# A change to a kernel

A Trainium2 kernel in Tile. Each change is traced through the code before it is run; then its result is given, and at the end why.

## The inputs

From the reference program:

~~~python
D_MODEL = 1024
BATCH = 1
SEQ = 512
DEPTH = 1
N_MEM = 256
GDN_HEADS = 8
GDN_DK = 128
GDN_DV = 128
GDN_KW = GDN_HEADS * GDN_DK
GDN_VW = GDN_HEADS * GDN_DV
SHORT_CONV = 4
CHUNK = 64
CONV_CH = D_MODEL
CONV_WIDTH = 31
XATTN_HEADS = 4
XATTN_HD = D_MODEL // XATTN_HEADS
D_FF = 2816
QKV_W = 2 * GDN_KW + GDN_VW
IN_SIZES = (QKV_W, GDN_VW, GDN_HEADS, GDN_HEADS, 2 * CONV_CH, 2 * D_MODEL)
IN_WIDTH = QKV_W + GDN_VW + 2 * GDN_HEADS + 2 * CONV_CH + 2 * D_MODEL
DN_ALPHA = (2 * DEPTH) ** 0.25
DN_BETA = (8 * DEPTH) ** -0.25
LN_EPS = 1e-5
RMS_EPS = 1e-6
kernel_name = "hybrid_gdn_conformer_deepnorm_block"
_first_inputs = setup_inputs
_narrow_inputs = setup_inputs
~~~

The reference program's inputs, by name, type and shape:

~~~text
x: float32 [1, 512, 1024]
mem: float32 [1, 256, 1024]
ffn1_wg: float32 [1, 1024, 2816]
ffn1_wu: float32 [1, 1024, 2816]
ffn1_wd: float32 [1, 2816, 1024]
ln1_g: float32 [1, 1024]
ln1_b: float32 [1, 1024]
w_in: float32 [1, 1024, 8208]
gdn_conv_qkv: float32 [1, 4, 3072]
gdn_a_log: float32 [1, 8]
gdn_dt_bias: float32 [1, 8]
gdn_norm_g: float32 [1, 128]
w_gdn_out: float32 [1, 1024, 1024]
conv_dw_w: float32 [1, 31, 1024]
conv_dw_b: float32 [1, 1024]
conv_ln_g: float32 [1, 1024]
conv_ln_b: float32 [1, 1024]
w_conv_out: float32 [1, 1024, 1024]
b_conv_out: float32 [1, 1024]
w_mix_out: float32 [1, 1024, 1024]
ln2_g: float32 [1, 1024]
ln2_b: float32 [1, 1024]
w_xq: float32 [1, 1024, 1024]
w_xkv: float32 [1, 1024, 2048]
w_xo: float32 [1, 1024, 1024]
ln3_g: float32 [1, 1024]
ln3_b: float32 [1, 1024]
ffn2_wg: float32 [1, 1024, 2816]
ffn2_wu: float32 [1, 1024, 2816]
ffn2_wd: float32 [1, 2816, 1024]
ln4_g: float32 [1, 1024]
ln4_b: float32 [1, 1024]
~~~

## The kernel

This version passes the check below. Parts that the changes do not touch are left out, as marked.

~~~python
from contextlib import ExitStack, contextmanager
import numpy as np
import concourse.bass as bass
import concourse.tile as tile
from concourse import mybir
F32 = mybir.dt.float32
F32R = mybir.dt.float32r
AF = mybir.ActivationFunctionType
ALU = mybir.AluOpType
AX = mybir.AxisListType
PSUM = bass.MemoryType.PSUM
DRAM = bass.MemoryType.DRAM
P = 128
SEQ = 512
D = 1024
KT = D // P
NT = SEQ // P
DFF = 2816
FT = DFF // P
TH = SEQ // 2
NMEM = 256
HEADS = 8
XH = 4
CW = 31
PAD = CW - 1
CPAGE = 544
NCHK = SEQ // P
LATE = 20000
PACE = dict(k=(6.6, 1.6, 4.6, 2.8), i=(37.5, 2, 3, 2, 2.3, 2, 2.5), b=(7.8, 1.25), s=(3.2, 2.1, 2.2, 1.8, 2.4, 2.1, 2.2, 1.5, 1.5, 3), q=(8, 5.5), v=(7.2,))
SLIP = 0
PAIRS = (2, 1)
GLU = 8 - sum(PAIRS)
WB = 4
BANKS = dict(prep=2, inv=1, scan=1)
LN_EPS = 1e-5
RMS_EPS = 1e-6
ALPHA = 2.0 ** 0.25
C_SC = 0
C_DW = C_SC + 96
C_DWB = C_DW + 8 * CW
C_BCO = C_DWB + 8
C_CLG = C_BCO + 8
C_CLB = C_CLG + 8
C_GNG = C_CLB + 8
C_ALOG = C_GNG + 1
C_DTB = C_ALOG + 8
NPAR = C_DTB + 8
K_ID, K_U, K_V, K_ONE, K_M16 = [i * P for i in range(5)]
NCON = 5 * P
def bc(ap, shape):
    return ap.broadcast_to(shape)
def paced(steps, waits):
    for _, w in zip(steps, waits, strict=True):
        yield w
class Agenda:
    def __init__(self):
        self.now, self.jobs = 0, []
    def start(self, chain):
        self._go([self.now, chain])
    def _go(self, job):
        w = next(job[1], None)
        if w is not None:
            job[0] += w
            self.jobs.append(job)
    def step(self):
        due = [j for j in self.jobs if j[0] <= self.now]
        for j in sorted(due, key=lambda j: j[0]):
            self.jobs.remove(j)
            j[0] = max(j[0], self.now - SLIP)
            self._go(j)
    def finish(self):
        while self.jobs:
            self.now = max(self.now, min(j[0] for j in self.jobs))
            self.step()
class Weights:
    def __init__(self, kn, seq, depth):
        self.kn, self.seq, self.n, self.depth = kn, seq, len(seq), depth
        self.made, self.pos, self.tiles, self.places = 0, 0, {}, {}
        self.limit = self.n
    def _make(self):
        kn, i = self.kn, self.made
        nc = kn.nc
        w = kn.wp.tile([P, 1024], F32, name=f"w{i}", tag="w", bufs=3)
        pool, th, tl, bufs, page = self.places.pop(i, (kn.wp, "wh", "wl", WB, 1024))
        step = page if i else 512
        for j in range(0, 1024, 1024 if i else 512):
            s = slice(j, j + (1024 if i else 512))
            kn.in_order(nc.sync.dma_start(w[:, s], kn.a["wall"][self.seq[i], :, s]))
        parts = []
        for j in range(0, 1024, step):
            if j % page == 0:
                ph = pool.tile([P, page], F32R, name=f"wh{i}_{j}", tag=th, bufs=bufs)
                pl = pool.tile([P, page], F32R, name=f"wl{i}_{j}", tag=tl, bufs=bufs)
            wh, wl = (t[:, j % page:j % page + step] for t in (ph, pl))
            kn.split(wh, wl, w[:, j:j + step])
            parts.append((wh, wl))
        self.tiles[i] = lambda s, e: tuple(t[:, s % step:(e - 1) % step + 1] for t in parts[s // step])
        self.made += 1
    def place(self, first, n, pool, th, tl, bufs, page=512):
        for i in range(self.pos + first, self.pos + first + n):
            assert i >= self.made
            self.places[i] = (pool, th, tl, bufs, page)
    def fill(self, n):
        while self.made < min(self.limit, self.pos + n):
            self._make()
    def next(self):
        self.fill(1 + self.depth)
        t = self.tiles.pop(self.pos)
        self.pos += 1
        return t
class Quads:
    TAGS = dict(a="wa", b="wb", c="w", d="wd", s="w")
    def __init__(self, kn, pool, base, lead):
        self.kn, self.pool, self.base, self.lead = kn, pool, base, lead
        self.blocks = {}
    def block(self, j, name):
        if (j, name) not in self.blocks:
            kn, tag = self.kn, self.TAGS[name]
            pool, bufs = (kn.wp, 3) if tag == "w" else (self.pool, 2)
            t = pool.tile([P, 1024], F32, name=kn.nm("w" + name), tag=tag, bufs=bufs)
            if name != "s":
                kn.in_order(kn.nc.sync.dma_start(t, kn.a["wall"][self.base + 4 * j + "abcd".index(name)]))
            self.blocks[j, name] = t
        return self.blocks[j, name]
    def load(self, j, names):
        for n in names:
            self.block(j, n)
    def sums(self, j):
        g = self.kn.nc.gpsimd
        a, c, d, s = (self.block(j, n) for n in "acds")
        g.tensor_tensor(s, c, d, op=ALU.add)
        g.tensor_tensor(c, a, c, op=ALU.subtract)
        g.tensor_tensor(a, s, a, op=ALU.subtract)
    def last_sum(self, j):
        a, b = self.block(j, "a"), self.block(j, "b")
        self.kn.nc.gpsimd.tensor_tensor(b, b, a, op=ALU.subtract)
    def operand(self, j, p):
        kn = self.kn
        if p in "12" and j < self.lead:
            return kn.W.next()
        src = self.block(j, {"1": "a", "2": "b", "6": "a", "7": "c", "5": "s", "3": "b", "4": "d"}[p])
        h = kn.wp.tile([P, 1024], F32R, name=kn.nm("qh"), tag="wh", bufs=WB)
        l = kn.wp.tile([P, 1024], F32R, name=kn.nm("ql"), tag="wl", bufs=WB)
        kn.split(h, l, src)
        return lambda s, e: (h[:, s:e], l[:, s:e])
class LayerNorm:
    def __init__(self, kn, pool, small, i, res, scale, eps, dst, to_x, tags=("lngb", 2, "row")):
        self.kn, self.pool, self.small, self.eps, self.dst, self.to_x = kn, pool, small, eps, dst, to_x
        self.scale = scale
        nc = kn.nc
        gtag, gbufs, rtag = tags
        self.g, self.b = (pool.tile([P, D], F32, name=kn.nm("lngb"), tag=gtag, bufs=gbufs) for _ in range(2))
        nc.sync.dma_start(self.g, kn.a[f"ln{i}"][:, 0:D])
        nc.sync.dma_start(self.b, kn.a[f"ln{i}"][:, D:2 * D])
        self.rows, self.stats = [], []
        for t in range(NT):
            r = pool.tile([P, D], F32, name=kn.nm("row"), tag=rtag, bufs=NT)
            nc.sync.dma_start(r, res[t * P:(t + 1) * P, :])
            self.rows.append(r)
            self.stats.append(small.tile([P, 2, 6], F32, name=kn.nm("st"), tag="st", bufs=NT))
    def during(self, t):
        if self.to_x and t >= 2:
            self.to_stream(t - 2)
    def after(self, half, t, ps):
        nc = self.kn.nc
        hs = slice(half * 512, (half + 1) * 512)
        r, st = self.rows[t], self.stats[t]
        nc.vector.scalar_tensor_tensor(r[:, hs], r[:, hs], self.scale, ps, op0=ALU.mult, op1=ALU.add)
        nc.vector.bn_stats(st[:, half], r[:, hs])
        if half:
            self.normalise(t)
    def normalise(self, t):
        nc, r = self.kn.nc, self.rows[t]
        mv = self.small.tile([P, 4], F32, name=self.kn.nm("mv"), tag="mv", bufs=NT)
        nc.vector.bn_aggr(mv[:, 0:2], self.stats[t])
        nc.vector.tensor_scalar(mv[:, 2:3], mv[:, 1:2], self.eps, None, op0=ALU.add)
        nc.gpsimd.tensor_tensor(mv[:, 3:4], mv[:, 2:3], self.kn.mh[:, 0:1], op=ALU.pow)
        hs = [slice(0, 512), slice(512, D)]
        for s in hs:
            nc.vector.scalar_tensor_tensor(r[:, s], r[:, s], mv[:, 0:1], self.g[:, s], op0=ALU.subtract, op1=ALU.mult)
        for s in hs:
            nc.vector.scalar_tensor_tensor(r[:, s], r[:, s], mv[:, 3:4], self.b[:, s], op0=ALU.mult, op1=ALU.add)
            nc.sync.dma_start(self.dst[t * P:(t + 1) * P, s], r[:, s])
    def to_stream(self, t):
        kn, r = self.kn, self.rows[t]
        for hf in range(2):
            tp = kn.gp()
            for c in range(4):
                k = 4 * hf + c
                kn.nc.tensor.transpose(tp[:, c * P:(c + 1) * P], r[:, k * P:(k + 1) * P], kn.ident)
            ks = slice(4 * hf, 4 * hf + 4)
            ts = slice(t % 2 * P, (t % 2 + 1) * P)
            kn.split(kn.xh[:, t // 2, ks, ts], kn.xl[:, t // 2, ks, ts], tp.rearrange("p (k t) -> p k t", t=P))
    def rest(self):
        return self.kn.a_four_first({2: lambda: self.to_stream(2), 3: lambda: self.to_stream(3)})
class Keep:
    def __init__(self, kn, hi, lo):
        self.kn, self.hi, self.lo = kn, hi, lo
    def during(self, t):
        pass
    def after(self, half, t, ps):
        s = slice(half * 512, (half + 1) * 512)
        self.kn.split(self.hi[:, t, s], self.lo[:, t, s], ps)
class Kern:
    def __init__(self, nc, tc, ctx, a, seq, quads):
        self.nc, self.tc, self.a, self.quads = nc, tc, a, quads
        lead = ctx.enter_context(tc.tile_pool(name="lead", bufs=1))
        lead.tile([P, 480], F32, name="lead")
        self.wp = ctx.enter_context(tc.tile_pool(name="wp", bufs=1))
        self.cp = ctx.enter_context(tc.tile_pool(name="cp", bufs=1))
        self.accp = ctx.enter_context(tc.tile_pool(name="accp", bufs=1, space=PSUM))
        self.dr = ctx.enter_context(tc.tile_pool(name="dr", bufs=1, space=DRAM))
        self.W = Weights(self, seq, 2)
        self.n, self.agenda, self.first_loads = 0, None, False
        cp = self.cp
        self.xh = cp.tile([P, 2, KT, TH], F32R, name="xh")
        self.xl = cp.tile([P, 2, KT, TH], F32R, name="xl")
        self.con = cp.tile([P, NCON], F32, name="con")
        self.par = cp.tile([P, 512], F32, name="par")
        self.ident = self.con[:, K_ID:K_ID + P]
        self.mh = self.par[:, NPAR:NPAR + 8]
    def load_consts(self):
        nc = self.nc
        self.in_order(nc.sync.dma_start(self.con, self.a["con"]))
        self.in_order(nc.sync.dma_start(self.par[:, 0:NPAR], self.a["par"]))
        self.zs = []
        for i in range(4):
            z = self.dr.tile([8 * (16 * SEQ + 16)], F32, name=f"zs{i}")
            self.in_order(nc.sync.dma_start(z, self.a["zero"]))
            self.zs.append(z)
        nc.vector.memset(self.mh, -0.5)
    def in_order(self, ins):
        if self.first_loads:
            self.tc.keep_in_program_order(ins)
    def nm(self, s):
        self.n += 1
        return f"{s}_{self.n}"
    def psum(self, tag):
        return self.ps.tile([P, 512], F32, name=self.nm(tag), tag=tag, bufs=self.banks[tag])
    def acc(self):
        return self.accp.tile([P, 512], F32, name=self.nm("acc"), tag="acc", bufs=4)
    def gp(self):
        return self.psum("gp")
    @contextmanager
    def psum_pool(self, name, **banks):
        with self.tc.tile_pool(name=name, bufs=1, space=PSUM, reuse_waits="tile") as self.ps:
            self.banks = banks
            yield
    @contextmanager
    def pages(self, name):
        with self.tc.tile_pool(name=name, bufs=1, reuse_waits="tile") as big, \
                self.tc.tile_pool(name=name + "s", bufs=1, reuse_waits="tile") as small:
            yield big, small
    def split(self, hi, lo, src):
        self.nc.scalar.copy(hi, src)
        self.nc.vector.tensor_tensor(lo, src, hi.bitcast(F32), op=ALU.subtract)
    def pcol(self, c, n=1):
        return self.par[:, c:c + n]
    def pin(self, ins, cols):
        if self.agenda:
            self.tc.keep_in_program_order(ins)
            self.agenda.now += max(cols, P) / 2400
    def mm(self, out, **kw):
        self.pin(self.nc.tensor.matmul(out, **kw), out.shape[-1] * (1 if kw["lhsT"].dtype == F32R else 4))
    def transpose4(self, out, src):
        for c in range(4):
            s = slice(c * P, (c + 1) * P)
            self.pin(self.nc.tensor.transpose(out[:, s], src[:, s], self.ident), 2 * P)
    def a_steps(self, ps, w, xh, xl, lo, hi, nk=KT):
        for k in range(nk):
            wh, wl = w(k * P, (k + 1) * P)
            self.mm(ps[:, lo:hi], lhsT=wh, rhs=xh(k, lo, hi), start=(k == 0), stop=False)
            self.mm(ps[:, lo:hi], lhsT=wl, rhs=xh(k, lo, hi), start=False, stop=False)
            self.mm(ps[:, lo:hi], lhsT=wh, rhs=xl(k, lo, hi), start=False, stop=(k == nk - 1))
            yield k
    def a_mm(self, ps, w, xh, xl, lo, hi, mid=None):
        for k in self.a_steps(ps, w, xh, xl, lo, hi):
            if mid and k == KT // 2:
                mid()
    def x_part(self, x, k, lo, hi):
        return x[:, :, k, :] if hi - lo == SEQ else x[:, lo // TH, k, lo % TH:(hi - 1) % TH + 1]
    def x_hi(self, k, lo, hi):
        return self.x_part(self.xh, k, lo, hi)
    def x_lo(self, k, lo, hi):
        return self.x_part(self.xl, k, lo, hi)
    def a_tile(self, xh=None, xl=None, n=SEQ):
        xh, xl = xh or self.x_hi, xl or self.x_lo
        ps = self.acc()
        self.a_mm(ps, self.W.next(), xh, xl, 0, n)
        return ps
    def a_four_first(self, between):
        xh, xl = self.x_hi, self.x_lo
        ws = [self.W.next() for _ in range(4)]
        ps = [self.acc() for _ in range(4)]
        for i, (p, w) in enumerate(zip(ps, ws)):
            self.a_mm(p, w, xh, xl, 0, 256, between.get(i))
        for p, w in zip(ps, ws):
            self.a_mm(p, w, xh, xl, 256, 512)
        return ps
    def b_mm(self, ps, w, k2, th, tl, first, last):
        wh, wl = w(k2 * 512, (k2 + 1) * 512)
        mm = self.nc.tensor.matmul
        mm(ps, lhsT=th, rhs=wh, start=first, stop=False)
        mm(ps, lhsT=th, rhs=wl, start=False, stop=False)
        mm(ps, lhsT=tl, rhs=wh, start=False, stop=last)
    def b_form(self, nk, hi, lo, ln, nt=NT, tail=4, ahead=None):
        nch = nk // 2
        if ahead:
            self.W.place(nk, *ahead)
        for half in range(2):
            ps = [(self.acc if half == 0 else self.gp)() for _ in range(nt)]
            if half and ahead:
                self.W.fill(nch + ahead[0])
            nt_out = min(nch, tail if half else 1)
            for ci in range(nch - nt_out):
                w = self.W.next()
# ... lines 317 to 322 left out
            for t in range(nt):
                ts = slice(t * P, (t + 1) * P)
                for j, w in enumerate(ws):
                    for k2 in range(2):
                        k = 2 * (nch - nt_out + j) + k2
                        self.b_mm(ps[t], w, k2, hi(k)[:, ts], lo(k)[:, ts], k == 0, k == nk - 1)
                    if half and j == nt_out // 2:
                        ln.during(t)
                ln.after(half, t, ps[t])
    def product(self, bank, w, xh, xl, first):
        for g in range(2):
            o = bank[:, g * TH:(g + 1) * TH]
            for k in range(4):
                wh, wl = w((4 * g + k) * P, (4 * g + k + 1) * P)
                for n, (a, b) in enumerate(((wh, xh(k)), (wl, xh(k)), (wh, xl(k)))):
                    self.tc.keep_in_program_order(self.nc.tensor.matmul(
                        o, lhsT=a, rhs=b, start=(first and g == k == n == 0), stop=False, skip_group_check=True))
    def stream_blocks(self, pool):
        nc = self.nc
        xh, xl = self.xh, self.xl
        f = {}
        def load(n, k0, t0, steps=1):
            f[n] = pool.tile([P, 4, TH], F32, name=f"x{n}", tag="h", bufs=FT // 2)
            q = 4 // steps
            for i in range(0, 4, q):
                self.in_order(nc.sync.dma_start(
                    f[n][:, i:i + q], self.a["xT"][k0 + i:k0 + i + q, :, t0:t0 + TH].rearrange("k p t -> p k t")))
        def raw(n, hf, k0, steps=1):
            q = 4 // steps
            for i in range(0, 4, q):
                self.split(xh[:, hf, k0 + i:k0 + i + q], xl[:, hf, k0 + i:k0 + i + q], f[n][:, i:i + q])
            return lambda k: xh[:, hf, k0 + k], lambda k: xl[:, hf, k0 + k]
        def two_parts(t):
            h = pool.tile([P, 4, TH], F32R, name=self.nm("th"), tag="th", bufs=4)
            l = pool.tile([P, 4, TH], F32R, name=self.nm("tl"), tag="tl", bufs=4)
            self.split(h, l, t)
            return lambda k: h[:, k], lambda k: l[:, k]
        x = {}
        load("a", 0, 0, 2)
        self.W.fill(1)
        x["1"] = raw("a", 0, 0, 2)
        load("c", 4, 0)
        self.W.fill(2)
        x["2"] = raw("c", 0, 4)
        load("b", 0, TH)
        load("d", 4, TH)
        self.W.fill(4)
        def combine():
            V, G = nc.vector, nc.gpsimd
            t1, t2 = (pool.tile([P, 4, TH], F32, name=self.nm("xt"), tag="h", bufs=FT // 2) for _ in range(2))
            V.tensor_tensor(t1, f["b"], f["a"], op=ALU.subtract)
            V.tensor_tensor(t2, f["d"], t1, op=ALU.subtract)
            x["6"] = two_parts(t2)
            G.tensor_tensor(f["b"], f["d"], f["b"], op=ALU.subtract)
            x["7"] = two_parts(f["b"])
            x["5"] = two_parts(t1)
            x["3"] = raw("d", 1, 4)
            G.tensor_tensor(f["c"], f["c"], t2, op=ALU.subtract)
            x["4"] = two_parts(f["c"])
        return x, combine
    def gate_up(self, i, pool, x, combine):
        nc = self.nc
        n = FT // 2
        lead = 2
        order = [(0, "1"), (0, "2"), (1, "1"), (1, "2"), (0, "6"), (0, "7"), (0, "5"), (1, "6"), (0, "3"), (1, "7"),
                 (0, "4"), (1, "5"), (2, "1"), (1, "3"), (2, "2"), (1, "4")]
        for j in range(2, n - 2):
            order += [(j, "6"), (j, "7"), (j, "5"), (j + 1, "1"), (j, "3"), (j + 1, "2"), (j, "4")]
        j = n - 2
        order += [(j, "6"), (j, "7"), (j, "5"), (j + 1, "1"), (j, "3"), (j + 1, "2"), (j + 1, "6"), (j + 1, "7"),
                  (j + 1, "5"), (j, "4"), (j + 1, "3"), (j + 1, "4")]
        assert len(order) == len(set(order)) == 7 * n
        at = {jp: s for s, jp in enumerate(order)}
        q = Quads(self, pool, self.quads[i], lead)
        self.W.limit = self.W.pos + 2 * lead
        ops, hs, X, Y, Z, sv = {}, [], {}, {}, {}, {}
        def tmp(tag):
            return pool.tile([P, SEQ], F32, name=self.nm(tag), tag=tag, bufs=2)
        def add_product(t, o):
            nc.scalar.activation(t[:, 0:TH], t[:, 0:TH], AF.Silu)
            nc.vector.tensor_tensor(o, t[:, 0:TH], t[:, TH:SEQ], op=ALU.mult)
        def ahead(s):
            for d, what in ((9, "load"), (6, "sums"), (2, "split")):
                if not s + d < len(order) or s + d < 0:
                    continue
                j, p = order[s + d]
                if what == "load":
                    if p == "6":
                        q.load(j, "cd")
                        if j < lead:
                            q.load(j, "ab")
                    elif p in "12" and j >= lead:
                        q.load(j, "ab"["12".index(p)])
                elif what == "sums":
                    if p == "6" and j < lead:
                        q.sums(j)
                    elif p == "3":
                        q.last_sum(j)
                elif (j, p) not in ops:
                    ops[j, p] = q.operand(j, p)
                    if p == "1" and j >= lead:
                        q.sums(j)
        for s in range(-9, 0):
# ... lines 426 to 428 left out
        for s, (j, p) in enumerate(order):
# ... lines 430 to 438 left out
            if p == "1":
                hs.append(pool.tile([P, 2, SEQ], F32, name=self.nm("h"), tag="h", bufs=FT // 2))
                sv[j, "p"] = tmp("sp")
                nc.scalar.copy(sv[j, "p"], X[j])
            elif p == "2":
                t = sv[j, "p"]
                nc.vector.tensor_tensor(t, Y[j], t, op=ALU.add)
                add_product(t, hs[j][:, 0, 0:TH])
            elif p == "6":
                sv[j, "u"] = tmp("su")
                nc.scalar.copy(sv[j, "u"], X[j])
            elif p == "5":
                t = tmp("sw")
                nc.scalar.copy(t, X[j])
                nc.vector.tensor_tensor(t, Z[j], t, op=ALU.add)
                add_product(t, hs[j][:, 1, TH:SEQ])
            elif p == "3":
                t = pool.tile([P, TH], F32, name=self.nm("s"), tag="s", bufs=2)
                nc.scalar.activation(t, X[j][:, 0:TH], AF.Silu)
                nc.vector.tensor_tensor(hs[j][:, 0, TH:SEQ], t, X[j][:, TH:SEQ], op=ALU.mult)
            elif p == "4":
                t = sv[j, "u"]
                nc.vector.tensor_tensor(t, Z[j], t, op=ALU.add)
                add_product(t, hs[j][:, 1, 0:TH])
            if self.first_loads and s == 8:
                self.load_consts()
                self.first_loads = False
        self.W.limit = self.W.n
        return hs
    def down(self, pool, hs, ln, tail, ahead):
        if ahead:
            self.W.place(FT, *ahead)
        ps = [(self.acc(), self.gp()) for _ in range(NT)]
        parts = {}
        def part(k):
            if k < FT and k not in parts:
                t = pool.tile([P, 2, SEQ], F32R, name=self.nm("hs"), tag=("wa", "wb", "wd")[k % 3], bufs=2)
                self.split(t[:, 0], t[:, 1], hs[k // 2][:, k % 2])
                parts[k] = t
        def mm(t, half, k, w):
            ts = slice(t * P, (t + 1) * P)
            self.b_mm(ps[t][half], w, half, parts[k][:, 0, ts], parts[k][:, 1, ts], k == 0, k == FT - 1)
# ... lines 481 to 489 left out
        if ahead:
            self.W.fill(tail + ahead[0])
        ws = [self.W.next() for _ in range(tail)]
        for t in range(NT):
# ... lines 494 to 499 left out
    def ffn_seven(self, i, res, dst):
        with self.psum_pool(f"psf{i}", gp=4), self.pages(f"ffn{i}") as (pool, small):
            self.first_loads = True
            x, combine = self.stream_blocks(pool)
            hs = self.gate_up(i, pool, x, combine)
            ln = LayerNorm(self, pool, small, 1 if i == 1 else 4, res, 2 * ALPHA, 4 * LN_EPS, dst, True,
                           tags=("tl", 4, "th"))
            self.down(pool, hs, ln, 4, (4, pool, "h", "h", FT // 2, 1024))
            self.first = ln.rest()
    def ffn(self, i, first, res, dst, to_x):
        nc, tc = self.nc, self.tc
        with self.psum_pool(f"psf{i}", gp=4), self.pages(f"ffn{i}") as (pool, small):
            hh, hl = [], []
            for f in range(FT):
                if f < 2 and not first:
                    g, u = self.first[2 * f:2 * f + 2]
                else:
                    g, u = self.a_tile(), self.a_tile()
                s = pool.tile([P, SEQ], F32, name=self.nm("s"), tag="s", bufs=2)
                nc.scalar.activation(s, g, AF.Silu)
                nc.vector.tensor_tensor(s, s, u, op=ALU.mult)
                h = pool.tile([P, SEQ], F32R, name=self.nm("hh"), tag="hh", bufs=FT)
                l = pool.tile([P, SEQ], F32R, name=self.nm("hl"), tag="hl", bufs=FT)
                self.split(h, l, s)
                hh.append(h)
                hl.append(l)
            ln = LayerNorm(self, pool, small, 1 if i == 1 else 4, res, 2 * ALPHA, 4 * LN_EPS, dst, to_x)
            self.b_form(FT, lambda k: hh[k], lambda k: hl[k], ln, ahead=(4, pool, "hh", "hl", FT) if to_x else None)
            if to_x:
                self.first = ln.rest()
    def gating(self, mp, ab):
        nc = self.nc
        absb = mp.tile([16, SEQ], F32, name="absb", tag="ug0", bufs=1)
        nc.scalar.copy(absb, ab[0:16, :])
        tp = self.psum("prep")
        for c in range(NCHK):
# ... lines 536 to 538 left out
        def new(s):
            return self.small.tile(sh, F32, name=self.nm(s), tag=s, bufs=1)
        av, sp, e, d, s, s2, p = (new(x) for x in ("ga", "gsp", "ge", "gd", "gs", "gs2", "gpl"))
        self.beta, self.eg, self.edec, self.egl, self.g = (new(x) for x in ("beta", "eg", "edec", "egl", "g"))
        V = nc.vector
        V.tensor_tensor(av, tv[:, :, 0:8], bc(self.pcol(C_DTB, 8).unsqueeze(1), sh), op=ALU.add)
        nc.scalar.activation(e, av, AF.Abs)
        nc.scalar.activation(e, e, AF.Exp, scale=-1.0)
        V.tensor_scalar(d, e, 2.0, None, op0=ALU.add)
        V.reciprocal(d, d)
        V.tensor_tensor(s, e, d, op=ALU.mult)
        V.tensor_tensor(s2, s, s, op=ALU.mult)
        V.tensor_scalar(p, s2, 1.0 / 15.0, None, op0=ALU.mult)
        for q in (13, 11, 9, 7, 5, 3):
            V.scalar_tensor_tensor(p, p, 1.0 / q, s2, op0=ALU.add, op1=ALU.mult)
        V.scalar_tensor_tensor(p, p, 1.0, s, op0=ALU.add, op1=ALU.mult)
        V.tensor_scalar(sp, av, 0.0, None, op0=ALU.max)
        V.scalar_tensor_tensor(sp, p, 2.0, sp, op0=ALU.mult, op1=ALU.add)
        ea = self.small.tile([P, HEADS], F32, name="ea", tag="ea", bufs=1)
        nc.scalar.activation(ea, self.pcol(C_ALOG, 8), AF.Exp)
        V.scalar_tensor_tensor(self.g, sp, -1.0, bc(ea.unsqueeze(1), sh), op0=ALU.mult, op1=ALU.mult)
        nc.scalar.activation(e, tv[:, :, 8:16], AF.Exp, scale=-1.0)
        V.tensor_scalar(e, e, 1.0, None, op0=ALU.add)
        V.reciprocal(self.beta, e)
        self.gh, self.gl = (self.small.tile(sh, F32R, name=n, tag=n, bufs=1) for n in ("gh", "gl"))
        self.split(self.gh, self.gl, self.g)
        self.later = mp.tile([P, P], F32R, name="later", tag="later", bufs=1)
        nc.scalar.copy(self.later, self.con[:, K_V:K_V + P])
        gf = self.g.rearrange("p c h -> p (c h)")
        cs = self.psum("prep")
# ... lines 569 to 572 left out
    def decay(self, mp, h):
        nc = self.nc
        ps = self.psum("prep")
        for i, (eng, g) in enumerate(((nc.vector, self.gh), (nc.vector, self.gl))):
            ug = mp.tile([P, NCHK, P], F32R, name=self.nm("ug"), tag=f"ug{i}", bufs=1)
# ... lines 578 to 580 left out
        dd = mp.tile([P, SEQ], F32, name=self.nm("dd"), tag="dd", bufs=9)
        nc.scalar.activation(dd, ps, AF.Exp)
        d3 = dd.rearrange("p (c i) -> p c i", i=P)
        nc.gpsimd.tensor_tensor(d3, d3, bc(self.con[:, K_U:K_U + P].unsqueeze(1), [P, NCHK, P]), op=ALU.mult)
        return dd
    def conv4(self, ps, dst, mt):
        nc = self.nc
        w = lambda j: self.pcol(C_SC + 4 * mt + j)
        nc.scalar.activation(dst, ps, AF.Copy, scale=w(3))
        for j in (2, 1, 0):
            o = 3 - j
            nc.vector.scalar_tensor_tensor(dst[:, o:], ps[:, :SEQ - o], w(j), dst[:, o:], op0=ALU.mult, op1=ALU.add)
        nc.scalar.activation(dst, dst, AF.Silu)
    def pool_pin(self, ins):
        if self.agenda:
            self.tc.keep_in_program_order(ins)
    def pool_tt(self, out, x, y, op):
        self.pool_pin(self.nc.gpsimd.tensor_tensor(out, x, y, op=op))
    def rsqrt(self, x):
        self.pool_tt(x, x, self.mh[:, 0:4], ALU.pow)
    def sumsq(self, hp, out, x):
        for c in range(NCHK):
            jk = hp.tile([P, P], F32, name=self.nm("jk"), tag="jk", bufs=2)
            self.nc.scalar.activation(jk, x[:, c * P:(c + 1) * P], AF.Square, accum_out=out[:, c:c + 1])
    def scaled(self, hp, tag, bufs, src, s):
        t = hp.tile([P, SEQ], F32, name=self.nm(tag), tag=tag, bufs=bufs)
        for c in range(NCHK):
            self.nc.scalar.activation(t[:, c * P:(c + 1) * P], src[:, c * P:(c + 1) * P], AF.Copy, scale=s[:, c:c + 1])
        return t
    def head_k(self, hp, h, ps, dd, st):
        nc = self.nc
        sm = lambda s, bufs=4: self.small2.tile([P, NCHK], F32, name=self.nm(s), tag=s, bufs=bufs)
        kT = hp.tile([P, SEQ], F32, name=self.nm("kT"), tag="kT", bufs=2)
# ... lines 614 to 619 left out
        yield
        nc.vector.tensor_scalar(rk, rk, RMS_EPS, None, op0=ALU.add)
        self.rsqrt(rk)
        nc.vector.tensor_tensor(skb, rk, self.beta[:, :, h], op=ALU.mult)
        nc.vector.tensor_tensor(skg, skb, self.eg[:, :, h], op=ALU.mult)
        nc.vector.tensor_tensor(skd, rk, self.edec[:, :, h], op=ALU.mult)
        kb = hp.tile([P, SEQ], F32, name=self.nm("kb"), tag="tmp", bufs=4)
        nc.vector.tensor_tensor(kb.rearrange("p (c d) -> p c d", d=P), tk.rearrange("p (c d) -> p c d", d=P),
                                bc(skb.unsqueeze(2), [P, NCHK, P]), op=ALU.mult)
        ktok = hp.tile([P, SEQ], F32, name=self.nm("ktok"), tag="ktok", bufs=3)
        nc.scalar.copy(ktok, tk)
        st.update(ktok=ktok, skg=skg, skd=skd)
        yield
        tkb = self.psum("prep")
        self.transpose4(tkb, kb)
        kbT = hp.tile([P, SEQ], F32, name=self.nm("kbT"), tag="tmp", bufs=4)
# ... lines 636 to 644 left out
        MT = hp.tile([P, SEQ], F32, name=self.nm("MT"), tag="MT", bufs=3)
# ... lines 646 to 648 left out
        bm = hp.tile([P, SEQ], F32, name=self.nm("bm"), tag="bm", bufs=2)
# ... lines 650 to 652 left out
    def invert_blocks(self, hp, st):
        nc = self.nc
        B, S, n = 16, SEQ, 32
        blk = hp.tile([n, B, B], F32, name=self.nm("blk"), tag="blk", bufs=2)
        X = hp.tile([n, B, B], F32, name=self.nm("xb"), tag="xb", bufs=2)
        tmp = hp.tile([n, 64], F32, name=self.nm("xt"), tag="xt", bufs=2)
        def diag(sc):
            return sc.rearrange("(b r) -> b r", b=8)[:, 0:B * S].rearrange("b (j s) -> b j s", s=S)
        sc = self.dr.tile([8 * (B * S + B)], F32, name=self.nm("scm"), tag="scm", bufs=2)
# ... lines 662 to 674 left out
        XT = hp.tile([n, B, B], F32, name=self.nm("xbt"), tag="xbt", bufs=2)
        self.pool_pin(nc.gpsimd.tensor_copy(XT, X.rearrange("p i j -> p j i")))
        for src, tag in ((X, "X"), (XT, "Y")):
# ... lines 678 to 681 left out
            st[tag] = hp.tile([P, SEQ], F32, name=self.nm(tag), tag=tag, bufs=3)
            nc.sync.dma_start(st[tag], z[0:P * S].rearrange("(p s) -> p s", s=S))
    def invert_rest(self, hp, st):
# ... lines 685 to 687 left out
        X, MT = st["X"], st["MT"]
        Y = st["Y"]
# ... lines 690 to 695 left out
        t1s = hp.tile([P, SEQ], F32, name=self.nm("t1"), tag="t1", bufs=2)
# ... lines 697 to 701 left out
        nc.vector.tensor_tensor(X, X, z, op=ALU.subtract)
        nc.vector.transpose(Y, X)
        yield
        G = 32
        g = lambda x, c: x[:, c * G:(c + 1) * G]
        t1 = self.psum("inv")
        t1s = hp.tile([P, SEQ], F32, name=self.nm("t1"), tag="t1", bufs=2)
# ... lines 709 to 727 left out
        H = 64
# ... lines 729 to 733 left out
        t1s = hp.tile([P, SEQ], F32, name=self.nm("t1"), tag="t1", bufs=2)
# ... lines 735 to 750 left out
    def head_q(self, hp, h, ps, st):
        nc = self.nc
        qT = hp.tile([P, SEQ], F32, name=self.nm("qT"), tag="qT", bufs=3)
# ... lines 754 to 757 left out
        sq = self.small2.tile([P, NCHK], F32, name=self.nm("ssq"), tag="ssq", bufs=4)
# ... lines 759 to 765 left out
        AT = hp.tile([P, SEQ], F32, name=self.nm("AT"), tag="AT", bufs=3)
        nc.vector.tensor_tensor(AT, aps, st["dd"], op=ALU.mult)
        st.update(qT=qT, AT=AT, ssq=sq)
    def head_v(self, hp, h, ps, st):
        vT = hp.tile([P, SEQ], F32, name=self.nm("vT"), tag="tmp", bufs=4)
        self.conv4(ps, vT, 16 + h)
        yield
        tv = self.psum("prep")
        self.transpose4(tv, vT)
        st["vb"] = self.scaled(hp, "vb", 3, tv, self.beta[:, :, h])
    def head_z(self, hp, h, ps, st):
        z = hp.tile([P, SEQ], F32, name=self.nm("z"), tag="z", bufs=3)
        self.nc.scalar.activation(z, ps, AF.Silu)
        st["z"] = z
    def scan(self, mp, hp, h, st, ozs):
        nc = self.nc
        mm = self.mm
        S = None
        o = st["vb"]
        sso = self.small2.tile([P, NCHK], F32, name=self.nm("sso"), tag="sso", bufs=2)
        for c in range(NCHK):
# ... lines 787 to 794 left out
            vn = hp.tile([P, P], F32, name=self.nm("vn"), tag="vn", bufs=2)
# ... lines 796 to 802 left out
            if c < NCHK - 1:
                Sn = hp.tile([P, P], F32, name=self.nm("S"), tag="S", bufs=4)
# ... lines 805 to 808 left out
                S = Sn
# ... lines 810 to 813 left out
            jk = hp.tile([P, P], F32, name=self.nm("jk"), tag="jk", bufs=2)
# ... lines 815 to 823 left out
        oz = mp.tile([P, SEQ], F32, name=self.nm("oz"), tag="dd", bufs=9)
        nc.vector.scalar_tensor_tensor(oz, t, self.pcol(C_GNG), st["z"], op0=ALU.mult, op1=ALU.mult)
        ozs.append(oz)
    def glu(self, mp, m, pl, pg):
        nc = self.nc
        c = mp.tile([P, CPAGE], F32, name=self.nm("c"), tag="c", bufs=8)
        self.pool_pin(nc.gpsimd.memset(c[:, 0:PAD], 0.0))
        nc.scalar.activation(c[:, PAD:PAD + SEQ], pg, AF.Sigmoid)
        nc.vector.tensor_tensor(c[:, PAD:PAD + SEQ], c[:, PAD:PAD + SEQ], pl, op=ALU.mult)
        return c
    def conv31(self, mp, m, c):
        nc = self.nc
        w = lambda j: self.pcol(C_DW + CW * m + j)
        a = mp.tile([P, SEQ], F32, name=self.nm("a31"), tag="a31", bufs=2)
        nc.vector.tensor_scalar(a, c[:, PAD:PAD + SEQ], w(CW - 1), self.pcol(C_DWB + m), op0=ALU.mult, op1=ALU.add)
        for j in range(CW - 2, 0, -1):
            nc.vector.scalar_tensor_tensor(a, c[:, j:j + SEQ], w(j), a, op0=ALU.mult, op1=ALU.add)
        nc.vector.scalar_tensor_tensor(c[:, 0:SEQ], c[:, 0:SEQ], w(0), a, op0=ALU.mult, op1=ALU.add)
    def conv_norm(self, mp, cs, t):
        nc = self.nc
        ts = slice(t * P, (t + 1) * P)
        zn = [mp.tile([P, 512], F32, name=self.nm("zn"), tag="a31", bufs=2) for _ in range(2)]
        st = self.small.tile([P, 2, 6], F32, name=self.nm("st"), tag="st", bufs=2)
        mv = self.small.tile([P, 4], F32, name=self.nm("mv"), tag="mv", bufs=2)
# ... lines 848 to 869 left out
    def mixers(self, res, dst):
        nc, tc = self.nc, self.tc
        S = 512
        with self.pages("mix") as (mp, self.small), ExitStack() as ctx:
            ctx.enter_context(self.psum_pool("psm", **BANKS))
            self.small.tile([P, 8], F32, name="pad")
            cs = []
            def glu(pl, pg):
                m = len(cs)
                cs.append(self.glu(mp, m, pl, pg))
                with tc.high_priority(offset=-LATE):
                    self.conv31(mp, m, cs[m])
# ... lines 882 to 892 left out
            with self.pages("heads") as (hp, self.small2):
                bufs = dict(kT=2, qT=3, ktok=3, MT=3, AT=3, vb=3, X=3, Y=3, tmp=4, z=3, bm=2, t1=2)
                def page(tag, dt=F32):
                    return hp.tile([P, S], dt, name=self.nm("pg"), tag=tag, bufs=bufs[tag])
# ... lines 897 to 900 left out
                def pages(srcs):
                    hi, lo = [], []
                    for s, th, tl in zip(srcs, hi_tags, lo_tags):
                        hi.append(page(th, F32R))
                        lo.append(page(tl, F32R))
                        self.split(hi[-1], lo[-1], s)
                    return hi, lo
                def gate(tag):
                    sg = page(tag)
                    nc.scalar.activation(sg, self.a_tile(), AF.Sigmoid)
                    return sg
                yp = []
                def tile_job(done):
                    ps = self.acc()
                    for k in self.a_steps(ps, self.W.next(), self.x_hi, self.x_lo, 0, SEQ):
                        if k == KT - 1:
                            done(ps)
                        yield
                def gate_done(tag):
                    def done(ps):
                        yp.append(page(tag))
                        nc.scalar.activation(yp[-1], ps, AF.Sigmoid)
                    return done
                sts = [{} for _ in range(HEADS)]
                def on_k(h):
                    def chain(ps):
                        yield from paced(self.head_k(hp, h, ps, dds[h], sts[h]), PACE["k"])
                        yield from paced(self.invert_rest(hp, sts[h]), PACE["i"])
                        yield from paced(self.scan(mp, hp, h, sts[h], ozs), PACE["s"])
                    return lambda ps: agenda.start(chain(ps))
                def on_q(h):
                    return lambda ps: agenda.start(paced(self.head_q(hp, h, ps, sts[h]), PACE["q"]))
                def on_v(h):
                    return lambda ps: agenda.start(paced(self.head_v(hp, h, ps, sts[h]), PACE["v"]))
                self.agenda = agenda = Agenda()
                for p in range(HEADS + 2):
# ... lines 937 to 940 left out
                    for _ in range(PAIRS[p] if p < len(PAIRS) else 0):
                        lin = []
                        jobs[1:1] = [lin.append, lambda ps, lin=lin: glu(lin[0], ps)]
                    if p >= 2:
                        jobs.insert(0, lambda ps, p=p: self.head_z(hp, p - 2, ps, sts[p - 2]))
                    for done in jobs:
                        for _ in tile_job(done):
                            agenda.step()
                agenda.finish()
                self.agenda = None
                oh, ol = pages(ozs)
                for t in range(NT):
                    for _ in self.conv_norm(mp, cs, t):
                        for m in (2 * t, 2 * t + 1):
                            ya = self.a_tile(lambda k, a, b: oh[k][:, a:b], lambda k, a, b: ol[k][:, a:b])
                            nc.vector.tensor_tensor(yp[m], yp[m], ya, op=ALU.mult)
                sgc = [gate(t) for t in late]
                ch, cl = pages([c[:, 0:S] for c in cs])
                yh, yl = [], []
                for m in range(8):
                    yc = self.a_tile(lambda k, a, b: ch[k][:, a:b], lambda k, a, b: cl[k][:, a:b])
                    nc.vector.scalar_tensor_tensor(sgc[m], yc, self.pcol(C_BCO + m), sgc[m], op0=ALU.add, op1=ALU.mult)
                    nc.vector.tensor_tensor(yp[m], yp[m], sgc[m], op=ALU.add)
                    h = mp.tile([P, S], F32R, name=self.nm("yh"), tag="dd", bufs=9)
                    l = mp.tile([P, S], F32R, name=self.nm("yl"), tag="c", bufs=8)
                    self.split(h, l, yp[m])
                    yh.append(h)
                    yl.append(l)
            ctx.close()
            with self.psum_pool("psl", gp=4), self.pages("ln2") as (lp, small):
                ln = LayerNorm(self, lp, small, 2, res, ALPHA, LN_EPS, dst, True)
                self.b_form(KT, lambda k: yh[k], lambda k: yl[k], ln)
                self.first = ln.rest()
    def xattn(self, res, dst):
        nc, tc = self.nc, self.tc
        N = NMEM
        with self.psum_pool("psx", gp=4), self.pages("xat") as (xp, small):
            qh, ql = [], []
            def qsplit(ps):
                h = xp.tile([P, SEQ], F32R, name=self.nm("qh"), tag="qh", bufs=8)
                l = xp.tile([P, SEQ], F32R, name=self.nm("ql"), tag="ql", bufs=8)
                self.split(h, l, ps)
                qh.append(h)
                ql.append(l)
# ... lines 985 to 989 left out
            for i in range(4):
                ms = xp.tile([P, 512], F32, name=self.nm("ms"), tag="ms", bufs=1)
                nc.sync.dma_start(ms, self.a["memT"][i])
                h = xp.tile([P, 512], F32R, name=self.nm("mmh"), tag="mmh", bufs=4)
                l = xp.tile([P, 512], F32R, name=self.nm("mml"), tag="mml", bufs=4)
                self.split(h, l, ms)
                mh.append(h)
                ml.append(l)
            mhk = lambda k: mh[k // 2][:, (k % 2) * N:(k % 2 + 1) * N]
            mlk = lambda k: ml[k // 2][:, (k % 2) * N:(k % 2 + 1) * N]
            kh = xp.tile([P, KT, N], F32R, name="kh")
            kl = xp.tile([P, KT, N], F32R, name="kl")
            for m in range(KT):
                ps = self.a_tile(lambda k, a, b: mhk(k), lambda k, a, b: mlk(k), N)
                self.split(kh[:, m], kl[:, m], ps[:, 0:N])
            vh = xp.tile([P, 2, D], F32R, name="vh")
            vl = xp.tile([P, 2, D], F32R, name="vl")
            mm = nc.tensor.matmul
            pes, oh, ol = {}, [], []
            def scores(hd):
                pes[hd] = []
                for t in range(NT):
# ... lines 1012 to 1018 left out
                    sm = small.tile([P, 4], F32, name=self.nm("sm"), tag="sm", bufs=8)
                    nc.vector.tensor_reduce(sm[:, 0:1], sp[:, 0:N], axis=AX.X, op=ALU.max)
                    nc.vector.tensor_scalar(sm[:, 1:2], sm[:, 0:1], -1.0 / 16.0, None, op0=ALU.mult)
                    pe = xp.tile([P, N], F32, name=self.nm("pe"), tag="pe", bufs=12)
                    nc.scalar.activation(pe, sp[:, 0:N], AF.Exp, bias=sm[:, 1:2], scale=1.0 / 16.0, accum_out=sm[:, 2:3])
                    nc.vector.reciprocal(sm[:, 3:4], sm[:, 2:3])
                    nc.vector.tensor_scalar(pe, pe, sm[:, 3:4], None, op0=ALU.mult)
                    pes[hd].append(pe)
            def transposed(hd):
                out = []
                pT = [self.gp(), self.gp()]
                for t, pe in enumerate(pes[hd]):
                    for mt in range(2):
                        nc.tensor.transpose(pT[mt][:, t * P:(t + 1) * P], pe[:, mt * P:(mt + 1) * P], self.ident)
                for mt in range(2):
                    h = xp.tile([P, SEQ], F32R, name=self.nm("pth"), tag="mmh", bufs=4)
                    l = xp.tile([P, SEQ], F32R, name=self.nm("ptl"), tag="mml", bufs=4)
                    self.split(h, l, pT[mt])
                    out.append((h, l))
                return out
            def values(hd, pt):
                for f in range(2):
# ... lines 1041 to 1047 left out
                    h = xp.tile([P, SEQ], F32R, name=self.nm("aoh"), tag="qh", bufs=8)
                    l = xp.tile([P, SEQ], F32R, name=self.nm("aol"), tag="ql", bufs=8)
                    self.split(h, l, op)
                    oh.append(h)
                    ol.append(l)
# ... lines 1053 to 1062 left out
            ln = LayerNorm(self, xp, small, 3, res, ALPHA, LN_EPS, dst, True)
            self.b_form(KT, lambda k: oh[k], lambda k: ol[k], ln, ahead=(2, xp, "mmh", "mml", 4))
            self.first = ln.rest()
    def run(self):
        nc = self.nc
        self.zi = 0
        rd = [self.dr.tile([SEQ, D], F32, name=f"res{i}") for i in range(3)]
        self.ffn_seven(1, self.a["x"], rd[0])
        self.mixers(rd[0], rd[1])
        self.xattn(rd[1], rd[2])
        self.ffn(2, False, rd[2], self.a["out"], False)
def a_chunks(w):
    k, n = w.shape
    return [np.ascontiguousarray(w[:, m * P:(m + 1) * P].reshape(KT, P, P).transpose(1, 0, 2)).reshape(P, 1024)
            for m in range(n // P)]
def b_chunks(w):
    k, n = w.shape
    return [np.ascontiguousarray(w[2 * i * P:2 * (i + 1) * P, h * 512:(h + 1) * 512].reshape(2, P, 512).transpose(1, 0, 2)).reshape(P, 1024)
            for h in range(n // 512) for i in range(k // (2 * P))]
def d_chunks(w):
    return [np.ascontiguousarray(w[k * P:(k + 1) * P]) for k in range(FT)]
def quad_chunks(a, b):
    out = []
    for j in range(FT // 2):
        for f, h in ((0, 0), (0, 1), (1, 0), (1, 1)):
            c = slice((2 * j + f) * P, (2 * j + f + 1) * P)
            out.append(np.concatenate([m[h * 512:(h + 1) * 512, c].reshape(4, P, P).transpose(1, 0, 2).reshape(P, 512)
                                       for m in (a, b)], axis=1))
    return out
def tiles_of(v, n):
    return np.asarray(v).reshape(n, P).T
def constants():
    con = np.zeros((P, NCON), np.float32)
    i = np.arange(P)
    k, n = i[:, None], i[None, :]
    con[:, K_ID:K_ID + P] = k == n
    con[:, K_U:K_U + P] = k <= n
    con[:, K_V:K_V + P] = k > n
    con[:, K_ONE:K_ONE + P] = 1.0
    con[:, K_M16:K_M16 + P] = (k // 32 == n // 32) & (k // 16 % 2 == 0) & (n // 16 % 2 == 1)
    return con
def lay_out(inp):
    g = {k: np.asarray(v) for k, v in inp.items()}
    w = {k: (v if k in ("x", "mem") else v[0]) for k, v in g.items()}
    chunks = quad_chunks(w["ffn1_wg"], w["ffn1_wu"])
    quads = {1: 0}
    seq = [0, 1, 4, 5]
    ahead = len(chunks)
    def ffn(n):
        a, b = a_chunks(w[f"ffn{n}_wg"]), a_chunks(w[f"ffn{n}_wu"])
        for p in zip(a, b):
            chunks.extend(p)
        chunks.extend(b_chunks(w[f"ffn{n}_wd"]))
    chunks.extend(d_chunks(w["ffn1_wd"]))
    win = w["w_in"]
    qkv, z, ab = win[:, 0:3072], win[:, 3072:4096], win[:, 4096:4112]
    lin, gate, ga, gc = (win[:, 4112 + i * 1024:4112 + (i + 1) * 1024] for i in range(4))
    tq, tz, tl, tg, tga, tgc = (a_chunks(m) for m in (qkv, z, lin, gate, ga, gc))
    tab = a_chunks(np.pad(ab, ((0, 0), (0, P - 16))))
    for m in range(GLU):
        if m == 2:
            chunks.extend(tab)
        chunks.extend((tl[m], tg[m]))
    for p in range(HEADS + 2):
        part = [tq[8 + p], tq[p], tq[16 + p]] if p < HEADS else tga[4 * (p - HEADS):4 * (p - HEADS) + 4]
        m = GLU + sum(PAIRS[:p + 1])
        for i in range(PAIRS[p] if p < len(PAIRS) else 0):
            part[1:1] = [tl[m - 1 - i], tg[m - 1 - i]]
        if p >= 2:
# ... lines 1132 to 1162 left out
    for i in range(1, 5):
        out[f"ln{i}"] = np.ascontiguousarray(np.broadcast_to(np.concatenate([w[f"ln{i}_g"], w[f"ln{i}_b"]]), (P, 2 * D)))
    return out, seq + list(range(ahead, len(chunks))), quads
def kernel(**inputs):
    import concourse.bacc as bacc
    from concourse.bass_utils import run_bass_kernel_spmd
    arrays, seq, quads = lay_out(inputs)
    nc = bacc.Bacc("TRN2", target_bir_lowering=False, num_devices=1)
    a = {n: nc.dram_tensor(n, v.shape, mybir.dt.from_np(v.dtype), kind="ExternalInput").ap() for n, v in arrays.items()}
    a["out"] = nc.dram_tensor("out", (SEQ, D), F32, kind="ExternalOutput").ap()
    with tile.TileContext(nc) as tc, ExitStack() as ctx:
        Kern(nc, tc, ctx, a, seq, quads).run()
    r = run_bass_kernel_spmd(nc, [arrays], core_ids=[0])
    return r.results[0]["out"].reshape(1, SEQ, D)
~~~

## The check

Each version is built for the chip and then run in the instruction-level simulator with its race detector on. The run must end, and the outputs must be finite and agree with the reference within bounds. A version can fail by a data race, a semaphore race, a deadlock, NaN or inf, wrong values, a read of memory that it has not written, or a refusal by the build. The simulator fills memory that was never written with NaN and refuses most reads of bytes that still belong to an earlier tile. Tile gives a tile its slot at its first write; tiles of one tag take their slots in the order in which the code first writes them, while other ready work may be reordered; a deadlock over slots is found when the kernel is built.

## Change 1, to the kernel above

~~~diff
--- before.py
+++ after.py
@@ -18,6 +18,7 @@
 DFF = 2816
 FT = DFF // P
 TH = SEQ // 2
+LEAD = 4
 NMEM = 256
 HEADS = 8
 XH = 4
@@ -126,14 +127,14 @@
         for n in names:
             self.block(j, n)
     def sums(self, j):
-        g = self.kn.nc.gpsimd
+        g = self.kn.nc.vector
         a, c, d, s = (self.block(j, n) for n in "acds")
         g.tensor_tensor(s, c, d, op=ALU.add)
         g.tensor_tensor(c, a, c, op=ALU.subtract)
         g.tensor_tensor(a, s, a, op=ALU.subtract)
     def last_sum(self, j):
         a, b = self.block(j, "a"), self.block(j, "b")
-        self.kn.nc.gpsimd.tensor_tensor(b, b, a, op=ALU.subtract)
+        self.kn.nc.vector.tensor_tensor(b, b, a, op=ALU.subtract)
     def operand(self, j, p):
         kn = self.kn
         if p in "12" and j < self.lead:
@@ -341,10 +342,12 @@
         nc = self.nc
         xh, xl = self.xh, self.xl
         f = {}
-        def load(n, k0, t0, steps=1):
+        def load(n, k0, t0, steps=1, between=None):
             f[n] = pool.tile([P, 4, TH], F32, name=f"x{n}", tag="h", bufs=FT // 2)
             q = 4 // steps
             for i in range(0, 4, q):
+                if i and between:
+                    between()
                 self.in_order(nc.sync.dma_start(
                     f[n][:, i:i + q], self.a["xT"][k0 + i:k0 + i + q, :, t0:t0 + TH].rearrange("k p t -> p k t")))
         def raw(n, hf, k0, steps=1):
@@ -358,35 +361,35 @@
             self.split(h, l, t)
             return lambda k: h[:, k], lambda k: l[:, k]
         x = {}
-        load("a", 0, 0, 2)
-        self.W.fill(1)
+        load("a", 0, 0, 2, lambda: self.W.fill(1))
         x["1"] = raw("a", 0, 0, 2)
         load("c", 4, 0)
         self.W.fill(2)
         x["2"] = raw("c", 0, 4)
+        self.W.fill(3)
         load("b", 0, TH)
         load("d", 4, TH)
-        self.W.fill(4)
+        self.W.fill(2 * LEAD)
         def combine():
-            V, G = nc.vector, nc.gpsimd
+            V = nc.vector
             t1, t2 = (pool.tile([P, 4, TH], F32, name=self.nm("xt"), tag="h", bufs=FT // 2) for _ in range(2))
             V.tensor_tensor(t1, f["b"], f["a"], op=ALU.subtract)
             V.tensor_tensor(t2, f["d"], t1, op=ALU.subtract)
             x["6"] = two_parts(t2)
-            G.tensor_tensor(f["b"], f["d"], f["b"], op=ALU.subtract)
+            V.tensor_tensor(f["b"], f["d"], f["b"], op=ALU.subtract)
             x["7"] = two_parts(f["b"])
             x["5"] = two_parts(t1)
             x["3"] = raw("d", 1, 4)
-            G.tensor_tensor(f["c"], f["c"], t2, op=ALU.subtract)
+            V.tensor_tensor(f["c"], f["c"], t2, op=ALU.subtract)
             x["4"] = two_parts(f["c"])
         return x, combine
     def gate_up(self, i, pool, x, combine):
         nc = self.nc
         n = FT // 2
-        lead = 2
-        order = [(0, "1"), (0, "2"), (1, "1"), (1, "2"), (0, "6"), (0, "7"), (0, "5"), (1, "6"), (0, "3"), (1, "7"),
-                 (0, "4"), (1, "5"), (2, "1"), (1, "3"), (2, "2"), (1, "4")]
-        for j in range(2, n - 2):
+        lead = LEAD
+        order = [(j, p) for j in range(lead) for p in "12"]
+        order += [(int(t[1]), t[0]) for t in "60 61 50 70 51 30 40 71 31 62 41 72 52 63 32 73 42 53 14 33 24 43".split()]
+        for j in range(lead, n - 2):
             order += [(j, "6"), (j, "7"), (j, "5"), (j + 1, "1"), (j, "3"), (j + 1, "2"), (j, "4")]
         j = n - 2
         order += [(j, "6"), (j, "7"), (j, "5"), (j + 1, "1"), (j, "3"), (j + 1, "2"), (j + 1, "6"), (j + 1, "7"),
@@ -408,9 +411,7 @@
                 j, p = order[s + d]
                 if what == "load":
                     if p == "6":
-                        q.load(j, "cd")
-                        if j < lead:
-                            q.load(j, "ab")
+                        q.load(j, "dcab" if j < lead else "cd")
                     elif p in "12" and j >= lead:
                         q.load(j, "ab"["12".index(p)])
                 elif what == "sums":
@@ -448,10 +449,8 @@
                 sv[j, "u"] = tmp("su")
                 nc.scalar.copy(sv[j, "u"], X[j])
             elif p == "5":
-                t = tmp("sw")
-                nc.scalar.copy(t, X[j])
-                nc.vector.tensor_tensor(t, Z[j], t, op=ALU.add)
-                add_product(t, hs[j][:, 1, TH:SEQ])
+                sv[j, "w"] = tmp("sw")
+                nc.scalar.copy(sv[j, "w"], X[j])
             elif p == "3":
                 t = pool.tile([P, TH], F32, name=self.nm("s"), tag="s", bufs=2)
                 nc.scalar.activation(t, X[j][:, 0:TH], AF.Silu)
@@ -460,6 +459,10 @@
                 t = sv[j, "u"]
                 nc.vector.tensor_tensor(t, Z[j], t, op=ALU.add)
                 add_product(t, hs[j][:, 1, 0:TH])
+            if p in "57" and (j, "w") in sv and j in Z:
+                t = sv[j, "w"]
+                nc.vector.tensor_tensor(t, Z[j], t, op=ALU.add)
+                add_product(t, hs[j][:, 1, TH:SEQ])
             if self.first_loads and s == 8:
                 self.load_consts()
                 self.first_loads = False
@@ -1106,7 +1109,7 @@
     w = {k: (v if k in ("x", "mem") else v[0]) for k, v in g.items()}
     chunks = quad_chunks(w["ffn1_wg"], w["ffn1_wu"])
     quads = {1: 0}
-    seq = [0, 1, 4, 5]
+    seq = [4 * j + i for j in range(LEAD) for i in range(2)]
     ahead = len(chunks)
     def ffn(n):
         a, b = a_chunks(w[f"ffn{n}_wg"]), a_chunks(w[f"ffn{n}_wu"])
~~~

### Trace

1. The diff, in order.
 - `LEAD = 4` is new.
 - `sums` and `last_sum` move from gpsimd to vector, on tags `w`, `wa`, `wb`, `wd`.
 - `load` gains `between`. `W.fill` is called in steps up to `2 * LEAD` = 8 (tags `w` with 3 bufs, `wh`/`wl` with `WB` = 4).
 - `combine` moves its two gpsimd subtracts to vector (tag `h`).
 - `lead` goes from 2 to 4 and `order` gets a new start.
 - Loads for j < lead become `"dcab"`.
 - `"5"` only copies X to `sw`. A new clause on `"57"` adds Z.
 - `seq` becomes eight wall indices.

2. Engine move. The operands of `sums`, `last_sum` and `combine` are all F32 SBUF tiles that start at partition 0, with equal shapes within each instruction. The Trainium skill's Vector page allows two SBUF tensor inputs and warns only when they start in different quadrants; here they share one. In-place writes such as `c, a, c` name identical ranges, and `tensor_tensor` has no 2-port mode. Legal.

3. Does `order` cover everything?
 - The lead gives 8 entries. The token string has 22: five products for each of j = 0..3, plus (4,1) and (4,2).
 - The loop for j = 4..8 adds 35 and the tail adds 12, so the total is 77 = 7·11. The assert holds.
 - Decoded, steps 8 to 18 are (0,6) (1,6) (0,5) (0,7) (1,5) (0,3) (0,4) (1,7) (1,3) (2,6) (1,4).

4. `seq` is 0,1,4,5,8,9,12,13. `operand` calls `W.next()` for `p in "12" and j < self.lead`, in order (0,1),(0,2),(1,1)…(3,2). Wall block 4j+i matches a and b of each j, and `W.limit = W.pos + 8` agrees. Values are right.

5. The new `"57"` clause.
 - For (0,5) at step 10, Z[0] belongs to product 7 at step 11. If Z is made there, the add fires once at (0,7).
 - For (2,7) then (2,5) it fires at 5. Product 4 comes after both in each case.
 - `sw` has 2 bufs: j=0 opens at 10 and closes at 11, j=1 opens at 12 and closes at 15. It fits.
 - `su` has two live (j = 0, 1) until (0,4) at 14, before (2,6) at 17. It fits.
 - The lines that allocate X, Y and Z are left out, so the PSUM count for four open X is not settled here.

6. Does `W.fill(8)` before any product stall? The fifth `wh` tile waits for the first to be released by product (0,1), whose inputs x["1"] and w0 are written earlier. The raw `w` tiles number 3: w7's DMA waits for the split of w4, which waits for that product. The DMA is pinned by `in_order` and traced ahead of pinned matmuls. Whether pinning couples different engines is not printed. If it acts per engine, there is no cycle; this stays possible only.

7. Tag `w` under the new order. `Quads.TAGS` maps both `c` and `s` to `"w"`, with `pool, bufs = (kn.wp, 3) if tag == "w"`. `ahead` uses distances 9, 6 and 2.
 - Load of j=0 (product 6 at step 8): s = -1, which writes c0.
 - Load of j=1 (step 9): s = 0, which writes c1.
 - `sums(0)`: s = 2, which writes s0.
 - `sums(1)`: s = 3, which writes s1.
 - After w0..w7 are split, the three slots hold c0, c1, s0. s1 is the fourth tile.

8. What releases a slot for s1?
 - c0 is last read by the split for (0,7), traced at s = 9.
 - s0 is last read by the split for (0,5), traced at s = 8.
 - c1 is read by `sums(1)` itself and then by the split for (1,7), at s = 13.
 - So s1 waits for the split of (0,5) or (0,7). Being traced later is not by itself a deadlock, since other ready work may be reordered. The question is whether those splits can run before s1 is written.

9. The splits of step 8 write tag `wh`: `h = kn.wp.tile([P, 1024], F32R, name=kn.nm("qh"), tag="wh", bufs=WB)`. In code order the tag's first writes are W0..W7, (0,6) at s = 6, (1,6) at s = 7, (0,5) at s = 8, (0,7) at s = 9. Tiles of one tag are first written in that order, so (0,5) may not take its `wh` slot before (1,6) has.

10. What does the split of (1,6) need? `"6": "a"`, so it reads a1 as left by `g.tensor_tensor(a, s, a, op=ALU.subtract)` in `sums(1)`, which reads s1. The chain is: split (1,6) needs s1; s1 needs a `w` slot; that slot needs split (0,5) or (0,7); both of those need split (1,6) first in tag `wh`. This is a cycle. It does not depend on timing, engine or pinning. Loading `dcab` instead of `cd`, `ab` does not matter, because c0, c1, s0 and s1 must all exist before (1,6), and none of them may be dropped by then.

11. Check against the earlier order: there (0,6),(0,7),(0,5) precede (1,6), so c0 and s0 are split in `wh` order ahead of (1,6), and s1 finds a slot. The new order with (1,6) ahead of (0,5) and (0,7) is what closes the loop. Could the left-out lines of `gate_up` undo it? They sit around calls of `ahead`; the tags, buffer counts and distances are all in printed lines.

12. Remaining places.
 - Tag `wa` has 2 bufs: a0 and a1 fit, and a2 (s = 8) waits for `last_sum(0)` at s = 7 and split (0,6) at s = 6, both earlier.
 - Tag `h` holds 6 stream tiles and then hs tiles, 11 slots. The a stream tile is released by `combine`, so the sixth hs tile finds room.
 - The `between` call only reorders the first weight DMA.

13. Weighing. The arithmetic, operand legality and weight indices close. Step 6 is only possible. The slot cycle of steps 7 to 10 holds on every schedule: four live tiles in a tag of three, with the release behind a later tile of `wh`. The forecast is that the build finds the deadlock over slots.

Verdict before the run: it deadlocks (chance of passing: 5 in 100).

### Result

The version deadlocked.

~~~text
DeadlockException: Deadlock detected!
Tile wd_41_433 (needed by I-434, InstDMACopy from kernel.py::123) is waiting for a slot of tag 'wd' of pool 'ffn1' (bufs=2); all of that tag's slots are held by wd_11_176, wd_15_184.
Tile lngb_292_2696 (needed by I-2698, InstDMACopy from kernel.py::154) is waiting for a slot of tag 'tl' of pool 'ffn1' (bufs=4); all of that tag's slots are held by tl_10_173, tl_4_157, tl_6_162, tl_8_166.
Tile row_294_2700 (needed by I-2701, InstDMACopy from kernel.py::159) is waiting for a slot of tag 'th' of pool 'ffn1' (bufs=4); all of that tag's slots are held by th_3_156, th_5_161, th_7_165, th_9_172.
Tile ws_27_280 (needed by I-281, InstTensorTensor from kernel.py::132) is waiting for a slot of tag 'w' of pool 'wp' (bufs=3); all of that tag's slots are held by wc_12_178, wc_16_186, ws_23_248.
If the tiles on a line above must be live at the same time, raise bufs= for their tag or give some of them another tag.
  line 1176, in kernel: with tile.TileContext(nc) as tc, ExitStack() as ctx:
~~~

## Trying a fix

Steps 7 to 10 found this cycle. `ws_27_280` is s1, asked for by line 132; `wc_12_178`, `wc_16_186` and `ws_23_248` are c0, c1 and s0, holding all three `w` slots. The s tiles need two slots of their own, in the ffn1 pool.

~~~diff
--- before.py
+++ after.py
@@ -111,5 +111,5 @@
         return t
 class Quads:
-    TAGS = dict(a="wa", b="wb", c="w", d="wd", s="w")
+    TAGS = dict(a="wa", b="wb", c="w", d="wd", s="ws")
     def __init__(self, kn, pool, base, lead):
         self.kn, self.pool, self.base, self.lead = kn, pool, base, lead
~~~

`block` gives tag `ws` two slots, so s0 and s1 coexist; s2 follows the split of (0,5). The wait for d2 then ends at the split of (0,4), which does not need d2. The printed ffn1 tiles grow by 8 KiB per partition, to about 205 KiB with the outer pools, under the 208 KiB usable. Left-out tiles or PSUM lines could still fail, but the closed cycle weighs more. Chance of passing: 83 in 100.

The patched version passed the check.

The run confirms that separate slots for s break the cycle, and that the added 8 KiB per partition fit; the patched version was not run on a chip. The patch cures the fault for the check and keeps the whole change, giving up only that space. "The s tiles need two slots of their own" is one choice, not a must: by the printed code, moving c off `w` would break the same chain. No other place needs mending.

## Why change 1 failed

The deciding rule is stated with the check: tiles of one tag are first written in code order, so a release can stand behind a tile of another tag. The build's message names the wait on `w`; the `wh` link is read from the code. Before the change the same tags held, but (0,7) and (0,5) preceded (1,6), so c0 and s0 could be split before s1 was needed.

On a chip. The build stops while the instructions are being ordered, so no program exists and nothing reaches a chip.

The trace in hindsight. The forecast was right, and steps 7 to 10 decided it.

Step 12 is false where it says the `between` call "only reorders the first weight DMA": `W.fill(1)` issues two DMAs of 512 columns for weight 0, and its two splits are also traced before the second half of the stream load. The step also leaves out tag `wd`: d2, asked for at s = 8, waits for the split of (0,4), traced at s = 12. That wait is harmless once s1 has a slot.

Step 5 left the PSUM count open, with Z's timing assumed from left-out lines; step 12's `h` tally also leans on the unseen call of `combine`. Step 6's doubt about `W.fill(8)` is settled: the message names no waiting lead weight, and the patched version keeps that call.

To carry over. When products are reordered over tags with few slots, list the live tiles of each tag at each new first write. If the slots are all held, check that at least one of them is released by uses that do not stand, in another tag's order, behind a tile whose first write needs the waiting tile.
